# A change to a kernel

A Trainium2 kernel in Tile. Each change is traced through the code before it is run; then its result is given, and at the end why.

## The inputs

From the reference program:

~~~python
D_MODEL = 1024
BATCH = 1
SEQ = 512
DEPTH = 2
HEAD_DIM = 64
N_BRANCH = 4
BRANCH_WIDTH = D_MODEL // N_BRANCH
POOL_WINDOWS = (2, 4, 8, 16)
N_POOL_GROUPS = len(POOL_WINDOWS)
POOL_GROUP = BRANCH_WIDTH // N_POOL_GROUPS
CONV_K = 3
MOBA_HEADS = BRANCH_WIDTH // HEAD_DIM
MOBA_BLOCK = 256
MOBA_TOPK = 3
MOBA_Q_CHUNK = 64
FOX_HEADS = BRANCH_WIDTH // HEAD_DIM
FOX_Q_BLOCK = 128
D_FF = 4 * D_MODEL
ROPE_THETA = 500000.0
ROPE_DIM = HEAD_DIM // 4
ALPHA = (2 * DEPTH) ** 0.25
BETA = (8 * DEPTH) ** -0.25
LN_EPS = 1e-5
FORGET_BIAS_INIT = 2.0
IN_SPLIT_WIDTHS = (BRANCH_WIDTH,) * 10 + (FOX_HEADS, N_BRANCH * D_MODEL)
IN_WIDTH = 10 * BRANCH_WIDTH + FOX_HEADS + N_BRANCH * D_MODEL
FORGET_COL0 = 10 * BRANCH_WIDTH
kernel_name = "hybrid_parallel_pool_conv_moba_fox_block"
_drawn_inputs = setup_inputs
def setup_inputs(seed: int = 0) -> dict:
    key = jax.random.key(seed)
    ks = jax.random.split(key, 24)
    f32 = jnp.float32
    nrm = lambda k, shape, s: jax.random.normal(k, shape, f32) * s
    x = jax.random.normal(ks[0], (BATCH, SEQ, D_MODEL), f32)
    c = jax.random.normal(ks[1], (BATCH, D_MODEL), f32)
    offsets = jax.random.randint(ks[2], (BATCH, 1), 0, 1024, dtype=jnp.int32)
    positions = jnp.arange(SEQ, dtype=jnp.int32)[None, :] + offsets
    w_ada = nrm(ks[3], (DEPTH, D_MODEL, 6 * D_MODEL), D_MODEL ** -0.5)
    b_ada = nrm(ks[4], (DEPTH, 6 * D_MODEL), 0.01)
    w_in = nrm(ks[5], (DEPTH, D_MODEL, IN_WIDTH), D_MODEL ** -0.5)
    b_in_raw = nrm(ks[6], (DEPTH, IN_WIDTH), 0.01)
    forget_b = FORGET_BIAS_INIT + nrm(ks[7], (DEPTH, FOX_HEADS), 0.1)
    b_in = jnp.concatenate([b_in_raw[:, :FORGET_COL0], forget_b,
                            b_in_raw[:, FORGET_COL0 + FOX_HEADS:]], axis=-1)
    w_pool = nrm(ks[8], (DEPTH, N_POOL_GROUPS, POOL_GROUP, POOL_GROUP), POOL_GROUP ** -0.5)
    pool_scale = 1.0 + nrm(ks[9], (DEPTH, BRANCH_WIDTH), 0.02)
    conv_w = nrm(ks[10], (DEPTH, CONV_K, BRANCH_WIDTH), CONV_K ** -0.5)
    w_branch = nrm(ks[11], (DEPTH, N_BRANCH, BRANCH_WIDTH, D_MODEL), BRANCH_WIDTH ** -0.5)
    w_o = nrm(ks[12], (DEPTH, D_MODEL, D_MODEL), BETA * D_MODEL ** -0.5)
    ln1_g = 1.0 + nrm(ks[13], (DEPTH, D_MODEL), 0.02)
    ln1_b = nrm(ks[14], (DEPTH, D_MODEL), 0.02)
    w_up = nrm(ks[15], (DEPTH, D_MODEL, D_FF), D_MODEL ** -0.5)
    b_up = nrm(ks[16], (DEPTH, D_FF), 0.01)
    w_down = nrm(ks[17], (DEPTH, D_FF, D_MODEL), BETA * D_FF ** -0.5)
    ln2_g = 1.0 + nrm(ks[18], (DEPTH, D_MODEL), 0.02)
    ln2_b = nrm(ks[19], (DEPTH, D_MODEL), 0.02)
    return {"x": x, "c": c, "positions": positions, "w_ada": w_ada, "b_ada": b_ada,
            "w_in": w_in, "b_in": b_in, "w_pool": w_pool, "pool_scale": pool_scale,
            "conv_w": conv_w, "w_branch": w_branch, "w_o": w_o, "ln1_g": ln1_g, "ln1_b": ln1_b,
            "w_up": w_up, "b_up": b_up, "w_down": w_down, "ln2_g": ln2_g, "ln2_b": ln2_b}
def setup_inputs(seed=0):
    import zlib
    import numpy as np
    out = dict(_drawn_inputs(seed))
    spreads = {}
    factors = {'b_ada': 3.251, 'pool_scale': 22.263, 'b_up': 8.0}
    for name, (base, spread) in spreads.items():
        noise = np.random.default_rng([zlib.crc32(name.encode()), seed]).standard_normal(out[name].shape)
        drawn = base * np.exp(spread * noise) if base else spread * noise
        out[name] = __import__('jax').numpy.asarray(drawn.astype(out[name].dtype))
    for name, factor in factors.items():
        out[name] = (out[name] * factor).astype(out[name].dtype)
    return out
~~~

## The kernel

This version passes the check below. Parts that the changes do not touch are left out, as marked.

~~~python
from contextlib import ExitStack
import concourse.bass as bass
import concourse.tile as tile
from concourse import mybir
from concourse._compat import with_exitstack
F32 = mybir.dt.float32
F32R = mybir.dt.float32r
BF16 = mybir.dt.bfloat16
I32 = mybir.dt.int32
AF = mybir.ActivationFunctionType
ALU = mybir.AluOpType
AX = mybir.AxisListType
PSUM = bass.MemoryType.PSUM
P = 128
D = 1024
T = 512
NT = T // P
KD = D // P
DEPTH = 2
FF = 4096
ALPHA = (2 * DEPTH) ** 0.25
EPS = 1e-5
C_MASK, C_TRI, C_ROT, C_IDENT, C_ICNT, C_IW, C_INV = 0, 128, 256, 384, 512, 544, 546
NCONST = 547
UNITS = 23
RAW_BUFS = 2
WHL_BUFS = 4
WHB_BUFS = 3
AW_BUFS = 2
T2_BUFS = 5
NH = 4
MOD_ACT = 2
O_OUTER = 4
D_OUTER = 28
GROUPS = [(0, 1), (1, 1), (2, 2), (4, 2), (6, 2)]
@with_exitstack
def decoder_kernel(ctx, tc, x, c, positions, w_ada, b_ada, w_in, b_in, w_pool, pool_scale, conv_w,
                   w_branch, w_o, ln1_g, ln1_b, w_up, b_up, w_down, ln2_g, ln2_b, consts, out):
    nc = tc.nc
    V, S, G, TE = nc.vector, nc.scalar, nc.gpsimd, nc.tensor
    cp = ctx.enter_context(tc.tile_pool(name="cp", bufs=1))
    up = ctx.enter_context(tc.tile_pool(name="up", bufs=UNITS))
    wp = ctx.enter_context(tc.tile_pool(name="wp", bufs=1))
    tp = ctx.enter_context(tc.tile_pool(name="tp", bufs=T2_BUFS))
    sp = ctx.enter_context(tc.tile_pool(name="sp", bufs=6))
    pp = ctx.enter_context(tc.tile_pool(name="pp", bufs=1, space=PSUM))
    cnt = [0]
    def nm(s):
        cnt[0] += 1
        return f"{s}_{cnt[0]}"
    def unit(shape=(P, 1024), dt=F32):
        return up.tile(list(shape), dt, tag="unit", name=nm("unit"))
    def t2(n=512, dt=F32):
        return tp.tile([P, n], dt, tag="t2", name=nm("t2"))
    def small(n=1, tag="s1"):
        return sp.tile([P, n], F32, tag=tag, name=nm("s"))
    PB = {"mm": 3, "br": 1, "S": 2, "tr": 2}
    def bank(tag):
        return pp.tile([P, 512], F32, tag=tag, name=nm("ps_" + tag), bufs=PB[tag])
    def rd(ap):
        return ap.bitcast(F32)
    def split(hi, lo, src):
        S.copy(hi, src)
        V.tensor_tensor(lo, src, rd(hi), op=ALU.subtract)
    def mm3(ps, wh, wl, ah, al, first, last):
        TE.matmul(ps, wh, ah, start=first, stop=False)
        TE.matmul(ps, wh, al, start=False, stop=False)
        TE.matmul(ps, wl, ah, start=False, stop=last)
    def load(dst, src):
        ins = nc.sync.dma_start(dst, src)
        if ordered[0]:
            tc.keep_in_program_order(ins)
            ordered[1] = ins.ins.name
        else:
            tc.add_manual_dep(ins.ins, ordered[1], mybir.DependencyInfo(
                mybir.DependencyClass.NoSync, mybir.DependencyReason.DATA), reason="after the start")
        return ins
    ordered = [True, None]
    later = []
    def flush_stores():
        while later:
            G.dma_start(*later.pop(0))
    c8 = cp.tile([KD, P], F32, name="c8")
    cst = cp.tile([P, NCONST], F32, name="cst")
    S.dma_start(c8, c[0].rearrange("(r p) -> r p", p=P))
    S.dma_start(cst, consts)
    xs = [unit() for _ in range(NT)]
    for i in range(NT):
        load(xs[i], x[0, i * P:(i + 1) * P, :])
    posi = t2(dt=I32)
    G.dma_start(posi, positions.broadcast_to([P, T]))
    ident = cst[:, C_IDENT:C_IDENT + P]
    mhalf = cp.tile([P, 1], F32, name="mhalf")
    G.memset(mhalf, -0.5)
    uT = wp.tile([P, KD, 2, T], F32R, name="uT")
    HALF = [slice(0, 512), slice(512, 1024)]
    scol, ccol = cp.tile([P, KD], F32, name="scol"), cp.tile([P, KD], F32, name="ccol")
    ps = bank("tr")
    TE.transpose(ps[:, :KD], c8, ident[:KD, :KD])
    V.tensor_copy(ccol, ps[:, :KD])
    S.activation(scol, ccol, AF.Tanh, scale=0.5)
    V.tensor_scalar(scol, scol, 1.0, 0.5, op0=ALU.add, op1=ALU.mult)
    V.tensor_tensor(scol, scol, ccol, op=ALU.mult)
    def mean_rstd(xt, sums):
        nmean, rstd = small(), small()
        if len(sums) == 2:
            V.tensor_scalar(nmean, sums[0], sums[1], -1.0 / D, op0=ALU.add, op1=ALU.mult)
        else:
            V.tensor_scalar(nmean, sums[0], -1.0 / D, None, op0=ALU.mult)
        S.activation(t2(1024, BF16), xt, AF.Square, bias=nmean, accum_out=rstd)
        return nmean, rstd
    def finish_rstd(rstd):
        V.tensor_scalar(rstd, rstd, 1.0 / D, EPS, op0=ALU.mult, op1=ALU.add)
        G.tensor_tensor(rstd, rstd, mhalf, op=ALU.pow)
    for xt in xs:
        st, mv, nb = small(12, "bn"), small(2, "mv"), small()
        for h in range(2):
            V.bn_stats(st[:, 6 * h:6 * h + 6], xt[:, HALF[h]])
        V.bn_aggr(mv, st.rearrange("p (a b) -> p a b", a=2))
        rstd = small()
        V.tensor_scalar(rstd, mv[:, 1:2], EPS, None, op0=ALU.add)
        G.tensor_tensor(rstd, rstd, mhalf, op=ALU.pow)
        V.tensor_scalar(nb, mv[:, 0:1], rstd, -1.0, op0=ALU.mult, op1=ALU.mult)
        S.activation(xt, xt, AF.Identity, bias=nb, scale=rstd)
    identb = cp.tile([P, P], BF16, name="identb")
    maskb = cp.tile([P, P], BF16, name="maskb")
    tri = cp.tile([P, P], F32R, name="tri")
    rot = cp.tile([P, P], F32R, name="rot")
    ones = cp.tile([P, P], F32R, name="ones")
    V.tensor_scalar(ones, ident, 0.0, 1.0, op0=ALU.mult, op1=ALU.add)
    V.tensor_copy(identb, ident)
    V.tensor_copy(maskb, cst[:, C_MASK:C_MASK + P])
    V.tensor_copy(tri, cst[:, C_TRI:C_TRI + P])
    V.tensor_copy(rot, cst[:, C_ROT:C_ROT + P])
    B_IN, B_GATE, B_UP, B_CONV, B_PS, B_ADA = 0, 18, 50, 82, 88, 90
    ADA_ROW = {0: B_ADA, 1: B_ADA + 8, 3: B_ADA + 16, 4: B_ADA + 24}
    cols, hgate, qbias, stage = [], [], [], []
    def bias_rows(l):
        st = unit()[:, 0:P]
        stage.append(st)
        def rows(dst, src, n):
            load(st[dst:dst + n, :], src.rearrange("(r p) -> r p", p=P))
        rows(B_ADA, b_ada[l, 0:2 * D], 16)
        rows(B_ADA + 16, b_ada[l, 3 * D:5 * D], 16)
        rows(B_IN, b_in[l, 0:2304], 18)
        rows(B_GATE, b_in[l, 2564:6660], 32)
        rows(B_UP, b_up[l], 32)
        load(st[B_CONV:B_CONV + 6, :], conv_w[l].rearrange("k (t p) -> (k t) p", p=P))
        rows(B_PS, pool_scale[l], 2)
    def bias_columns(l):
        st = stage[l]
        ps = bank("tr")
        n = B_ADA + 32
        TE.transpose(ps[:, :n], st[:n], ident[:n, :n])
        cl = cp.tile([P, n], F32, name=f"cols{l}")
        V.tensor_copy(cl, ps[:, :n])
        for ch in (1, 4):
            a = cl[:, ADA_ROW[ch]:ADA_ROW[ch] + KD]
            V.tensor_scalar(a, a, 1.0, None, op0=ALU.add)
        cols.append(cl)
        hg = cp.tile([P, 32], F32, name=f"hgate{l}")
        V.tensor_scalar(hg, cl[:, B_GATE:B_GATE + 32], 0.5, None, op0=ALU.mult)
        hgate.append(hg)
        qb = cp.tile([P, 18], F32, name=f"qb{l}")
        V.tensor_scalar(qb, cl[:, 0:18], 0.125, None, op0=ALU.mult)
        qbias.append(qb)
    dp = ctx.enter_context(tc.tile_pool(name="dp", bufs=1, space=bass.MemoryType.DRAM))
    xmid = dp.tile([2, T, D], F32, name="xmid")
    csd = dp.tile([P, 2, T], F32, name="csd")
    def rotary_tables(cossin):
        COS, SIN = cossin[:, 0], cossin[:, 1]
        ang, kk = t2(), t2()
        V.tensor_copy(ang, posi)
        V.tensor_scalar(ang, ang, cst[:, C_INV:C_INV + 1], None, op0=ALU.mult)
        MAGIC = 12582912.0
        V.tensor_scalar(kk, ang, 0.15915494309189535, MAGIC, op0=ALU.mult, op1=ALU.add)
        V.tensor_scalar(kk, kk, MAGIC, None, op0=ALU.subtract)
        for part in (6.28125, 0.0019350051879882812, 3.0199159819812327e-07):
            V.scalar_tensor_tensor(ang, kk, -part, ang, op0=ALU.mult, op1=ALU.add)
        V.tensor_scalar(ang, ang, 3.1415925, -3.1415925, op0=ALU.min, op1=ALU.max)
        S.activation(SIN, ang, AF.Sin)
        S.activation(kk, ang, AF.Sin, scale=0.5)
        V.tensor_tensor(kk, kk, kk, op=ALU.mult)
        V.tensor_scalar(COS, kk, -2.0, 1.0, op0=ALU.mult, op1=ALU.add)
        G.dma_start(csd, cossin)
    adac = [[None] * 6 for _ in range(DEPTH)]
    gate_row = [[None] * 6 for _ in range(DEPTH)]
    def ada_cols(l, ch, t0, hl, n, ps, c0, act=False):
        for t in range(n):
            for a in range(2):
# ... lines 191 to 198 left out
    def ada_chunk(l, ch):
        acc = unit()
        gate = ch in (2, 5)
        if gate:
            G.memset(acc, 0.0)
            load(acc[0:1, :], b_ada[l:l + 1, ch * D:(ch + 1) * D])
        for h in range(2):
            for k in range(KD):
                aw = wp.tile([P, 512], F32, tag="aw", name=nm("aw"), bufs=AW_BUFS)
                c0 = ch * D + h * 512
                load(aw, w_ada[l, k * P:(k + 1) * P, c0:c0 + 512])
                a = acc[:, h * 512:h * 512 + 512]
                if k == 0 and not gate:
                    V.tensor_scalar(a, aw, scol[:, 0:1], None, op0=ALU.mult)
                else:
                    V.scalar_tensor_tensor(a, aw, scol[:, k:k + 1], a, op0=ALU.mult, op1=ALU.add)
                yield
        hl = [unit((P, 2, 512), F32R) for _ in range(2)]
        for h in range(2):
            split(hl[h][:, 0], hl[h][:, 1], acc[:, h * 512:h * 512 + 512])
        if gate:
            row = unit()
            for h in range(2):
                ps = bank("br")
                TE.matmul(ps, ones, hl[h][:, 0], start=True, stop=False)
                TE.matmul(ps, ones, hl[h][:, 1], start=False, stop=True)
                S.copy(row[:, h * 512:h * 512 + 512], ps)
            gate_row[l][ch] = row
        else:
            ps = bank("br")
            adac[l][ch] = cp.tile([P, KD], F32, name=f"ada{l}_{ch}")
            for h in range(2):
                ada_cols(l, ch, 4 * h, hl[h], 4, ps, 8 * h)
    pending = []
    def ada_step(n=1):
        for _ in range(n):
            while pending:
                try:
                    next(pending[0])
                    break
                except StopIteration:
                    pending.pop(0)
    def ada_flush():
        while pending:
            ada_step()
    def norm_tail(xt, grow, gb, bb, ps):
        sums = [small(), small()]
        for h in range(2):
            cs = HALF[h]
            V.tensor_tensor(ps[h], ps[h], grow[:, cs], op=ALU.mult)
            V.scalar_tensor_tensor(xt[:, cs], xt[:, cs], ALPHA, ps[h], op0=ALU.mult, op1=ALU.add,
                                   accum_out=sums[h])
        nmean, rstd = mean_rstd(xt, sums)
        t = unit()
        V.scalar_tensor_tensor(t, xt, nmean, gb, op0=ALU.add, op1=ALU.mult)
# ... lines 254 to 259 left out
        return sums
    def modulate(l, sc, sh, xt, sums, i):
        nmean, rstd = mean_rstd(xt, sums)
        finish_rstd(rstd)
        V.tensor_tensor(nmean, nmean, rstd, op=ALU.mult)
# ... lines 265 to 284 left out
    def load_raw(shape, parts, tag="raw"):
        raw = wp.tile([P] + list(shape), F32, tag=tag, name=nm(tag), bufs=RAW_BUFS)
        for dst, src in parts:
# ... lines 288 to 290 left out
    def whl(shape):
        return wp.tile([P] + list(shape), F32R, tag="whl", name=nm("whl"), bufs=WHL_BUFS)
    def kcols(w, c0, n):
        return w[:, c0:c0 + n].rearrange("(k p) m -> p k m", p=P)
    def col_weights(w, c0, n=256):
        raw = load_raw((KD, n), [(lambda r: r, kcols(w, c0, n))])
        for j in range(n // P):
            t = whl((2, KD, P))
            split(t[:, 0], t[:, 1], raw[:, :, j * P:(j + 1) * P])
            yield t
    def project(w, tiles, evac, nh):
        heads = []
        for ci, c0 in enumerate(tiles):
            for j, t in enumerate(col_weights(w, c0)):
                idx = 2 * ci + j
                if idx < nh:
                    ps = bank("mm" if idx < PB["mm"] else "br")
                    for k in range(KD):
                        mm3(ps[:, 0:256], t[:, 0, k], t[:, 1, k], uT[:, k, 0, 0:256], uT[:, k, 1, 0:256],
                            k == 0, k == KD - 1)
                    heads.append((idx, ps, t))
                    if len(heads) == nh:
                        for i2, p2, tt in heads:
                            for k in range(KD):
                                mm3(p2[:, 256:512], tt[:, 0, k], tt[:, 1, k], uT[:, k, 0, 256:512],
                                    uT[:, k, 1, 256:512], k == 0, k == KD - 1)
                            evac(i2, p2)
                else:
                    ps = bank("mm")
                    for k in range(KD):
                        mm3(ps, t[:, 0, k], t[:, 1, k], uT[:, k, 0], uT[:, k, 1], k == 0, k == KD - 1)
                    evac(idx, ps)
                if idx >= nh + 1:
                    flush_stores()
                ada_step(ada_rate[0])
    ada_rate = [2]
    def evac_split(dst, ps, bias):
        S.activation(dst[:, 0], ps, AF.Identity, bias=bias)
        V.scalar_tensor_tensor(dst[:, 1], ps, bias, rd(dst[:, 0]), op0=ALU.add, op1=ALU.subtract)
    def token_values(l, c0, n):
        w = w_in[l]
        vb = sp.tile([P, 260], F32, tag="vb", name=nm("vb"), bufs=2)
        load(vb[:, :n], b_in[l:l + 1, c0:c0 + n].broadcast_to([P, n]))
        raw = load_raw((KD, n), [(lambda r: r, kcols(w, c0, n))])
        th, tl = whl((KD, n)), whl((KD, n))
        split(th, tl, raw)
        vh, vl = unit((P, NT, 256), F32R), unit((P, NT, 256), F32R)
        z = None
        if n > 256:
            z = small(16, "z")
        for i in range(NT):
            ps = bank("mm")
            cs = slice(i * P, (i + 1) * P)
            for k in range(KD):
                mm3(ps[:, :n], uT[:, k, 0, cs], uT[:, k, 1, cs], th[:, k], tl[:, k], k == 0, k == KD - 1)
            vt = t2()
            V.tensor_tensor(vt[:, :n], ps[:, :n], vb[:, :n], op=ALU.add)
            split(vh[:, i], vl[:, i], vt[:, 0:256])
            if z is not None:
                V.tensor_copy(z[:, 4 * i:4 * i + 4], vt[:, 256:260])
        return vh, vl, z
    def attention(qs, ks, vh, vl, bias):
        ys = []
        for pr in range(2):
            y = unit((P, 2, T), F32R)
            ys.append(y)
            for hh in range(2):
                h = 2 * pr + hh
                hp = slice(64 * hh, 64 * hh + 64)
                vs = slice(P * pr, P * pr + P)
                pta = unit((P, 2, 2, 256), F32R)
                ptb = [unit((P, 4, 256), F32R) for _ in range(2)]
                pts = [[pta[:, a], ptb[a]] for a in range(2)]
                for a in range(2):
                    G.memset(rd(pts[a][0][:, 1, 0:P]), 0.0)
                    G.memset(rd(pts[a][1][:, 3, 0:P]), 0.0)
                for i in range(NT):
                    nv = P * (i + 1)
                    n = max(256, nv)
                    qc = slice(i * P, (i + 1) * P)
                    sps = bank("S")
                    TE.matmul(sps[:, :n], qs[pr][hp, 0, qc], ks[pr][hp, 0, :n], start=True, stop=False)
                    TE.matmul(sps[:, qc], identb, maskb, start=False, stop=False)
                    if bias is not None:
                        hb = slice(32 * h, 32 * h + 32)
                        TE.matmul(sps[:, :n], bias[0][hb, qc], bias[1][hb, :n], start=False, stop=False,
                                  tile_position=(32 * h, 0))
                    TE.matmul(sps[:, :n], qs[pr][hp, 0, qc], ks[pr][hp, 1, :n], start=False, stop=False)
                    TE.matmul(sps[:, :n], qs[pr][hp, 1, qc], ks[pr][hp, 0, :n], start=False, stop=True)
                    mx, sm = small(), small()
                    V.reduce_max(mx, sps[:, :nv], axis=AX.X, negate=True)
                    pr_ = t2()
                    S.activation(pr_[:, :nv], sps[:, :nv], AF.Exp, bias=mx, accum_out=sm)
                    V.reciprocal(sm, sm)
                    V.tensor_scalar(pr_[:, :nv], pr_[:, :nv], sm, None, op0=ALU.mult)
                    tps = bank("tr")
                    for j in range(i + 1):
                        TE.transpose(tps[:, j * P:(j + 1) * P], pr_[:, j * P:(j + 1) * P], ident)
                    oc = slice((i % 2) * P, (i % 2) * P + P)
                    src = tps[:, :nv].rearrange("p (j q) -> p j q", q=P)
                    split(pts[0][i // 2][:, 0:i + 1, oc], pts[1][i // 2][:, 0:i + 1, oc], src)
                av = bank("mm")
                for half in range(2):
                    nj = 2 * half + 2
                    oc = slice(256 * half, 256 * half + 256)
                    for j in range(nj):
                        mm3(av[:, oc], vh[:, j, vs], vl[:, j, vs], pts[0][half][:, j], pts[1][half][:, j],
                            j == 0, j == nj - 1)
                split(y[hp, 0], y[hp, 1], av[hp, :])
        return ys
    def forget_rows(z):
        mn, e, s, s2, acc = (small(16, "lf") for _ in range(5))
        V.tensor_scalar(mn, z, 0.0, None, op0=ALU.min)
        S.activation(e, z, AF.Abs)
        S.activation(e, e, AF.Exp, scale=-1.0)
        V.tensor_scalar(s, e, 2.0, None, op0=ALU.add)
        V.reciprocal(s, s)
        V.tensor_tensor(s, s, e, op=ALU.mult)
        V.tensor_tensor(s2, s, s, op=ALU.mult)
        V.tensor_scalar(acc, s2, 1.0 / 15, None, op0=ALU.mult)
        for q in (13, 11, 9, 7, 5, 3):
            V.scalar_tensor_tensor(acc, acc, 1.0 / q, s2, op0=ALU.add, op1=ALU.mult)
        V.scalar_tensor_tensor(acc, acc, 1.0, s, op0=ALU.add, op1=ALU.mult)
        V.scalar_tensor_tensor(acc, acc, -2.0, mn, op0=ALU.mult, op1=ALU.add)
        lh = sp.tile([P, 16], F32R, tag="lh", name=nm("lh"), bufs=2)
        ll = sp.tile([P, 16], F32R, tag="lh", name=nm("ll"), bufs=2)
        V.tensor_copy(lh, acc)
        V.tensor_tensor(ll, acc, rd(lh), op=ALU.subtract)
        ps = bank("br")
        for i in range(NT):
            for j in range(i + 1):
                for a, lx in enumerate((lh, ll)):
                    TE.matmul(ps[:, 4 * i:4 * i + 4], tri if j == i else ones, lx[:, 4 * j:4 * j + 4],
                              start=(j == 0 and a == 0), stop=(j == i and a == 1))
        cum = small(16, "lf")
        V.tensor_copy(cum, ps[:, 0:16])
        ch = sp.tile([P, 16], F32R, tag="lh", name=nm("ch"), bufs=2)
        V.tensor_copy(ch, cum)
        c4 = cum.rearrange("p (i h) -> p i h", h=4)
        h4 = rd(ch).rearrange("p (i h) -> p i h", h=4)
        stg = unit((P, 2, NT, 4, 32))
        stq, stk = stg[:, 0], stg[:, 1]
        G.memset(stg, 0.0)
        G.memset(stq[:, :, :, 2:4], 1.0)
        G.memset(stk[:, :, :, 0:2], 1.0)
        V.tensor_copy(stq[:, :, :, 0], h4)
        V.tensor_tensor(stq[:, :, :, 1], c4, h4, op=ALU.subtract)
        V.tensor_scalar(stk[:, :, :, 2], stq[:, :, :, 0], -1.0, None, op0=ALU.mult)
        V.tensor_scalar(stk[:, :, :, 3], stq[:, :, :, 1], -1.0, None, op0=ALU.mult)
        res = unit((P, 2, T), F32R)
        for a in range(2):
            ps = bank("tr")
            for i in range(NT):
                TE.transpose(ps[:, i * P:(i + 1) * P], stg[:, a, i].rearrange("p h c -> p (h c)"), ident)
            S.copy(res[:, a], ps)
        return res[:, 0], res[:, 1]
    def bcast(row):
        b = unit()
        load(b, row.broadcast_to([P, 1024]))
        return b
    def out_project(w, nk, n_outer, act, finish, g_row, b_row, xsrc):
        accs = []
        for tags in (("tr", "tr"), ("S", "S"), ("mm", "mm"), ("mm", "br")):
            accs.append([bank(t) for t in tags])
        def block(k, i, ah, al, wh, wl):
            cs = slice(i * P, (i + 1) * P)
# ... lines 457 to 459 left out
        held = []
        raw = None
# ... lines 462 to 487 left out
    def first_projection(w, tiles, evac):
        n = 2 * len(tiles)
        banks = [bank(t) for t in ("mm", "mm", "mm", "br", "S", "S")[:n]]
        adac[0][0], adac[0][1] = cp.tile([P, KD], F32, name="ada0_0"), cp.tile([P, KD], F32, name="ada0_1")
        wts = [None] * KD
        def load_ada(k0, g):
            kp = 4 // g
            aw = [unit((P, kp, 2, g * P)) for _ in range(2 * g)]
            for a, t in enumerate(aw):
                for q in range(2):
                    load(t[:, :, q], kcols(w_ada[0, kp * P * a:kp * P * (a + 1)], q * D + k0 * P, g * P))
            return aw
        def load_rows(k):
            raw = unit((P, n // 2, 256))
            a = 0
            while a < n // 2:
                b = a + 1
                while b < n // 2 and tiles[b] == tiles[b - 1] + 256:
                    b += 1
                load(raw[:, a:b].rearrange("p a m -> p (a m)"),
                     w[k * P:(k + 1) * P, tiles[a]:tiles[b - 1] + 256])
                a = b
            return raw
        def ada_first(k0, g, aw):
            kp = 4 // g
            both = unit((P, 2, 2 * g * P))
            for kk in range(KD):
                src = aw[kk // kp][:, kk % kp].rearrange("p q m -> p (q m)")
                acc = both[:, kk % 2]
                if kk < 2:
                    V.tensor_scalar(acc, src, scol[:, kk:kk + 1], None, op0=ALU.mult)
                else:
                    V.scalar_tensor_tensor(acc, src, scol[:, kk:kk + 1], acc, op0=ALU.mult, op1=ALU.add)
            V.tensor_tensor(both[:, 0], both[:, 0], both[:, 1], op=ALU.add)
            return both[:, 0]
        def ada_sums(k0, g, acc):
            hl = unit((P, 2, 2 * g * P), F32R)
            split(hl[:, 0], hl[:, 1], acc)
            ps = bank("tr")
            for q in range(2):
                ada_cols(0, q, k0, hl[:, :, q * g * P:(q + 1) * g * P], g, ps, 2 * g * q, True)
        def prepare(k, raw):
            ps = bank("tr")
            for i in range(NT):
                TE.transpose(ps[:, i * P:(i + 1) * P], xs[i][:, k * P:(k + 1) * P], ident)
            v = t2()
            S.activation(v, ps, AF.Identity, bias=adac[0][0][:, k:k + 1], scale=adac[0][1][:, k:k + 1])
            split(uT[:, k, 0], uT[:, k, 1], v)
            wts[k] = whl((2, n // 2, 256))
            split(wts[k][:, 0], wts[k][:, 1], raw)
        def products(k):
            for m in range(n):
                ms = slice((m % 2) * P, (m % 2) * P + P)
                mm3(banks[m], wts[k][:, 0, m // 2, ms], wts[k][:, 1, m // 2, ms], uT[:, k, 0], uT[:, k, 1],
                    k == 0, k == KD - 1)
        raws = [None] * KD
        def loads(k):
            raws[k] = load_rows(k)
            return load_ada(k, 1)
        aws = [loads(0)]
        bias_rows(0)
        bias_columns(0)
        aws.append(loads(1))
        accs = [ada_first(0, 1, aws[0])]
        for k in range(-2, KD):
            if 0 <= k < KD - 1:
                products(k)
            if k + 3 < KD:
                if len(aws) < min(KD, k + 5):
                    aws.append(loads(len(aws)))
                accs.append(ada_first(k + 3, 1, aws[k + 3]))
            if k + 2 < KD:
                ada_sums(k + 2, 1, accs[k + 2])
                prepare(k + 2, raws[k + 2])
        rotary_tables(cossin)
        products(KD - 1)
        for m in range(n):
            evac(m, banks[m])
    for l in range(DEPTH):
        pending += [ada_chunk(l, ch) for ch in (2, 3, 4)]
        qk = [None] * 4
        def rotary_evac(idx, ps):
            scale = 0.125 if idx < 2 else 1.0
            b = (qbias[l] if idx < 2 else cols[l])[:, 8 + idx:9 + idx]
            qf = t2()
            S.activation(qf, ps, AF.Identity, bias=b, scale=scale)
            tmp = unit((P, 2, T), F32R)
            split(tmp[:, 0], tmp[:, 1], qf)
            rp = bank("S")
            TE.matmul(rp, rot, tmp[:, 0], start=True, stop=False)
            TE.matmul(rp, rot, tmp[:, 1], start=False, stop=True)
            a = t2()
            V.tensor_tensor(a, rp, SIN, op=ALU.mult)
            V.tensor_tensor(qf, qf, COS, op=ALU.mult)
            V.tensor_tensor(qf, qf, a, op=ALU.add)
            q = unit((P, 2, T), F32R)
            split(q[:, 0], q[:, 1], qf)
            qk[idx] = q
        cossin = unit((P, 2, T))
        COS, SIN = cossin[:, 0], cossin[:, 1]
        if l:
            load(cossin, csd)
        if l == 0:
            first_projection(w_in[l], [1024, 1280], rotary_evac)
            ordered[0] = False
            bias_rows(1)
            bias_columns(1)
        else:
            project(w_in[l], [1024, 1280], rotary_evac, NH)
        vh, vl, _ = token_values(l, 1536, 256)
        y_moba = attention(qk[0:2], qk[2:4], vh, vl, None)
        cl = cols[l]
        y_pool = [None, None]
        def pool_evac(idx, ps):
            pe = t2(528)
            G.memset(pe[:, 0:16], 0.0)
            pv = pe[:, 16:528]
            S.activation(pv, ps, AF.Identity, bias=cl[:, idx:idx + 1])
            cur, w = pe, 1
            sums = {}
# ... lines 608 to 666 left out
        def gates(n, ys):
            for dp in range(4):
                raw = load_raw((KD, 256), [(lambda r: r, kcols(w_in[l], 2564 + n * D + dp * 256, 256))])
                rawb = load_raw((2, 256), [(lambda r: r, w_branch[l, n, :, dp * 256:dp * 256 + 256]
                                            .rearrange("(k p) m -> p k m", p=P))], "rawb")
                for j in range(2):
                    d = 2 * dp + j
                    t = whl((2, KD, P))
                    split(t[:, 0], t[:, 1], raw[:, :, j * P:(j + 1) * P])
                    tb = wp.tile([P, 2, 2, P], F32R, tag="whb", name=nm("whb"), bufs=WHB_BUFS)
                    split(tb[:, 0], tb[:, 1], rawb[:, :, j * P:(j + 1) * P])
                    ps = bank("mm")
                    for k in range(KD):
                        mm3(ps, t[:, 0, k], t[:, 1, k], uT[:, k, 0], uT[:, k, 1], k == 0, k == KD - 1)
                    tg = t2()
                    S.activation(tg, ps, AF.Tanh, bias=hgate[l][:, n * KD + d:n * KD + d + 1], scale=0.5)
                    bp = bank("br")
                    for k in range(2):
                        mm3(bp, tb[:, 0, k], tb[:, 1, k], ys[k][:, 0], ys[k][:, 1], k == 0, k == 1)
                    m = merged[dp][:, j]
                    if n == 0:
                        V.scalar_tensor_tensor(m, tg, 1.0, bp, op0=ALU.add, op1=ALU.mult)
                    else:
                        V.scalar_tensor_tensor(tg, tg, 1.0, bp, op0=ALU.add, op1=ALU.mult)
                        V.tensor_tensor(m, m, tg, op=ALU.add)
                    if n == 3:
                        hl = unit((P, 2, T), F32R)
                        S.activation(hl[:, 0], m, AF.Identity, scale=0.5)
                        V.scalar_tensor_tensor(hl[:, 1], m, 0.5, rd(hl[:, 0]), op0=ALU.mult, op1=ALU.subtract)
                        mhl[d] = hl
                    ada_step(ada_rate[0])
        gates(0, y_pool)
        fqk = [None] * 4
        def fox_evac(idx, ps):
            q = unit((P, 2, T), F32R)
            if idx < 2:
                qf = t2()
                S.activation(qf, ps, AF.Identity, bias=qbias[l][:, 14 + idx:15 + idx], scale=0.125)
                split(q[:, 0], q[:, 1], qf)
            else:
                evac_split(q, ps, cl[:, 14 + idx:15 + idx])
            fqk[idx] = q
        vh, vl, z = token_values(l, 2304, 260)
        cqk = forget_rows(z)
        project(w_in[l], [1792, 2048], fox_evac, 0)
        y_fox = attention(fqk[0:2], fqk[2:4], vh, vl, cqk)
        gates(1, y_conv)
        gates(2, y_moba)
        gates(3, y_fox)
        ada_flush()
        pending += [ada_chunk(l, 5)] + ([ada_chunk(l + 1, 0), ada_chunk(l + 1, 1)] if l + 1 < DEPTH else [])
        def finish1(i, xt, rows, ps):
            st = norm_tail(xt, gate_row[l][2], *rows, ps)
            later.append((xmid[0, i * P:(i + 1) * P, :], xt))
            modulate(l, 4, 3, xt, st, i)
        out_project(w_o[l], KD, O_OUTER, lambda k: (mhl[k][:, 0], mhl[k][:, 1]), finish1,
                    ln1_g[l:l + 1, :], ln1_b[l:l + 1, :], x[0] if l == 0 else xmid[1])
        hts = [unit((P, 2, T)) for _ in range(FF // P // 2)]
        def up_evac(idx, ps):
# ... lines 726 to 730 left out
        def h_hl(k):
            t = unit((P, 2, T), F32R)
            split(t[:, 0], t[:, 1], hts[k // 2][:, k % 2])
            return t[:, 0], t[:, 1]
        def finish2(i, xt, rows, ps):
            last = l + 1 == DEPTH
            st = norm_tail(xt, gate_row[l][5], *rows, ps)
# ... lines 738 to 744 left out
_INS = ["x", "c", "positions", "w_ada", "b_ada", "w_in", "b_in", "w_pool", "pool_scale", "conv_w",
# ... lines 746 to 749 left out
    cst = np.zeros((P, NCONST), np.float32)
# ... lines 751 to 760 left out
    for idx in range(2):
# ... lines 762 to 769 left out
def kernel(**inputs):
# ... lines 771 to 775 left out
    for name in _INS:
        a = np.ascontiguousarray(inputs[name])
        arrays[f"in_{name}_dram"] = a
        args.append(nc.dram_tensor(f"in_{name}_dram", a.shape, mybir.dt.from_np(a.dtype), kind="ExternalInput").ap())
    cst = _constants()
    arrays["in_consts_dram"] = cst
    args.append(nc.dram_tensor("in_consts_dram", cst.shape, F32, kind="ExternalInput").ap())
    args.append(nc.dram_tensor("out_0_dram", (1, T, D), F32, kind="ExternalOutput").ap())
# ... lines 784 to 788 left out
~~~

## The check

Each version is built for the chip and then run in the instruction-level simulator with its race detector on. The run must end, and the outputs must be finite and agree with the reference within bounds. A version can fail by a data race, a semaphore race, a deadlock, NaN or inf, wrong values, a read of memory that it has not written, or a refusal by the build. The simulator fills memory that was never written with NaN and refuses most reads of bytes that still belong to an earlier tile. Tile gives a tile its slot at its first write; tiles of one tag take their slots in the order in which the code first writes them, while other ready work may be reordered; a deadlock over slots is found when the kernel is built.

## Change 1, to the kernel above

~~~diff
--- before.py
+++ after.py
@@ -20,19 +20,25 @@
 FF = 4096
 ALPHA = (2 * DEPTH) ** 0.25
 EPS = 1e-5
-C_MASK, C_TRI, C_ROT, C_IDENT, C_ICNT, C_IW, C_INV = 0, 128, 256, 384, 512, 544, 546
+C_IDENT, C_ICNT, C_IW, C_INV, C_MASK, C_TRI, C_ROT = 0, 128, 160, 162, 163, 291, 419
 NCONST = 547
-UNITS = 23
+NKEPT = 163
+UNITS = 24
 RAW_BUFS = 2
 WHL_BUFS = 4
-WHB_BUFS = 3
+WHB_BUFS = 2
 AW_BUFS = 2
 T2_BUFS = 5
 NH = 4
+ATT_RATE = 2
+ATT_RATE2 = 2
 MOD_ACT = 2
 O_OUTER = 4
 D_OUTER = 28
 GROUPS = [(0, 1), (1, 1), (2, 2), (4, 2), (6, 2)]
+START = [(t[0], int(t[1])) for t in (
+    "x0 x1 L0 x2 x3 b0 L1 L2 N0 n1 A0 N2 n3 A1 S0 P0 L3 A2 S1 P1 M0 L4 S2 A3 P2 M1 P3 M2 S3 A4 P4 M3 P5 M4 S4 "
+    "P6 M5 P7 M6 R0 M7").split()]
 @with_exitstack
 def decoder_kernel(ctx, tc, x, c, positions, w_ada, b_ada, w_in, b_in, w_pool, pool_scale, conv_w,
                    w_branch, w_o, ln1_g, ln1_b, w_up, b_up, w_down, ln2_g, ln2_b, consts, out):
@@ -81,12 +87,11 @@
         while later:
             G.dma_start(*later.pop(0))
     c8 = cp.tile([KD, P], F32, name="c8")
-    cst = cp.tile([P, NCONST], F32, name="cst")
+    cst = cp.tile([P, NKEPT], F32, name="cst")
+    cst2 = t2()[:, 0:NCONST - NKEPT]
     S.dma_start(c8, c[0].rearrange("(r p) -> r p", p=P))
-    S.dma_start(cst, consts)
-    xs = [unit() for _ in range(NT)]
-    for i in range(NT):
-        load(xs[i], x[0, i * P:(i + 1) * P, :])
+    S.dma_start(cst, consts[:, 0:NKEPT])
+    S.dma_start(cst2, consts[:, NKEPT:NCONST])
     posi = t2(dt=I32)
     G.dma_start(posi, positions.broadcast_to([P, T]))
     ident = cst[:, C_IDENT:C_IDENT + P]
@@ -112,15 +117,22 @@
     def finish_rstd(rstd):
         V.tensor_scalar(rstd, rstd, 1.0 / D, EPS, op0=ALU.mult, op1=ALU.add)
         G.tensor_tensor(rstd, rstd, mhalf, op=ALU.pow)
-    for xt in xs:
-        st, mv, nb = small(12, "bn"), small(2, "mv"), small()
-        for h in range(2):
-            V.bn_stats(st[:, 6 * h:6 * h + 6], xt[:, HALF[h]])
-        V.bn_aggr(mv, st.rearrange("p (a b) -> p a b", a=2))
-        rstd = small()
-        V.tensor_scalar(rstd, mv[:, 1:2], EPS, None, op0=ALU.add)
-        G.tensor_tensor(rstd, rstd, mhalf, op=ALU.pow)
-        V.tensor_scalar(nb, mv[:, 0:1], rstd, -1.0, op0=ALU.mult, op1=ALU.mult)
+    def normalize(xt, by_act):
+        nb = small()
+        if by_act:
+            s0 = small()
+            S.activation(t2(1024, BF16), xt, AF.Identity, accum_out=s0)
+            nmean, rstd = mean_rstd(xt, [s0])
+            finish_rstd(rstd)
+            V.tensor_tensor(nb, nmean, rstd, op=ALU.mult)
+        else:
+            st, mv, rstd = small(12, "bn"), small(2, "mv"), small()
+            for h in range(2):
+                V.bn_stats(st[:, 6 * h:6 * h + 6], xt[:, HALF[h]])
+            V.bn_aggr(mv, st.rearrange("p (a b) -> p a b", a=2))
+            V.tensor_scalar(rstd, mv[:, 1:2], EPS, None, op0=ALU.add)
+            G.tensor_tensor(rstd, rstd, mhalf, op=ALU.pow)
+            V.tensor_scalar(nb, mv[:, 0:1], rstd, -1.0, op0=ALU.mult, op1=ALU.mult)
         S.activation(xt, xt, AF.Identity, bias=nb, scale=rstd)
     identb = cp.tile([P, P], BF16, name="identb")
     maskb = cp.tile([P, P], BF16, name="maskb")
@@ -128,10 +140,12 @@
     rot = cp.tile([P, P], F32R, name="rot")
     ones = cp.tile([P, P], F32R, name="ones")
     V.tensor_scalar(ones, ident, 0.0, 1.0, op0=ALU.mult, op1=ALU.add)
+    ones32 = cp.tile([P, 2], F32, name="ones32")
+    V.tensor_copy(ones32, rd(ones[:, 0:2]))
     V.tensor_copy(identb, ident)
-    V.tensor_copy(maskb, cst[:, C_MASK:C_MASK + P])
-    V.tensor_copy(tri, cst[:, C_TRI:C_TRI + P])
-    V.tensor_copy(rot, cst[:, C_ROT:C_ROT + P])
+    V.tensor_copy(maskb, cst2[:, C_MASK - NKEPT:C_MASK - NKEPT + P])
+    V.tensor_copy(tri, cst2[:, C_TRI - NKEPT:C_TRI - NKEPT + P])
+    V.tensor_copy(rot, cst2[:, C_ROT - NKEPT:C_ROT - NKEPT + P])
     B_IN, B_GATE, B_UP, B_CONV, B_PS, B_ADA = 0, 18, 50, 82, 88, 90
     ADA_ROW = {0: B_ADA, 1: B_ADA + 8, 3: B_ADA + 16, 4: B_ADA + 24}
     cols, hgate, qbias, stage = [], [], [], []
@@ -241,6 +255,21 @@
     def ada_flush():
         while pending:
             ada_step()
+    between = []
+    debt = [0.0]
+    def between_step(rate):
+        debt[0] += rate
+        while debt[0] >= 1.0:
+            debt[0] -= 1.0
+            while between:
+                try:
+                    next(between[0])
+                    break
+                except StopIteration:
+                    between.pop(0)
+    def between_flush():
+        while between:
+            between_step(1)
     def norm_tail(xt, grow, gb, bb, ps):
         sums = [small(), small()]
         for h in range(2):
@@ -323,6 +352,7 @@
                 if idx >= nh + 1:
                     flush_stores()
                 ada_step(ada_rate[0])
+                between_step(ATT_RATE)
     ada_rate = [2]
     def evac_split(dst, ps, bias):
         S.activation(dst[:, 0], ps, AF.Identity, bias=bias)
@@ -349,56 +379,72 @@
             if z is not None:
                 V.tensor_copy(z[:, 4 * i:4 * i + 4], vt[:, 256:260])
         return vh, vl, z
-    def attention(qs, ks, vh, vl, bias):
-        ys = []
+    def attention(qs, ks, vh, vl, bias, ys):
+        def logits(pr, hh, i):
+            h = 2 * pr + hh
+            hp = slice(64 * hh, 64 * hh + 64)
+            nv = P * (i + 1)
+            n = max(256, nv)
+            qc = slice(i * P, (i + 1) * P)
+            sps = bank("S")
+            TE.matmul(sps[:, :n], qs[pr][hp, 0, qc], ks[pr][hp, 0, :n], start=True, stop=False)
+            TE.matmul(sps[:, qc], identb, maskb, start=False, stop=False)
+            if bias is not None:
+                hb = slice(32 * h, 32 * h + 32)
+                TE.matmul(sps[:, :n], bias[0][hb, qc], bias[1][hb, :n], start=False, stop=False,
+                          tile_position=(32 * h, 0))
+            TE.matmul(sps[:, :n], qs[pr][hp, 0, qc], ks[pr][hp, 1, :n], start=False, stop=False)
+            TE.matmul(sps[:, :n], qs[pr][hp, 1, qc], ks[pr][hp, 0, :n], start=False, stop=True)
+            mx, sm = small(), small()
+            V.reduce_max(mx, sps[:, :nv], axis=AX.X, negate=True)
+            pr_ = t2()
+            S.activation(pr_[:, :nv], sps[:, :nv], AF.Exp, bias=mx, accum_out=sm)
+            V.reciprocal(sm, sm)
+            V.tensor_scalar(pr_[:, :nv], pr_[:, :nv], sm, None, op0=ALU.mult)
+            return pr_
+        def transpose(pts, i, pr_):
+            nv = P * (i + 1)
+            tps = bank("tr")
+            for j in range(i + 1):
+                TE.transpose(tps[:, j * P:(j + 1) * P], pr_[:, j * P:(j + 1) * P], ident)
+            oc = slice((i % 2) * P, (i % 2) * P + P)
+            src = tps[:, :nv].rearrange("p (j q) -> p j q", q=P)
+            split(pts[0][:, 0:i + 1, oc], pts[1][:, 0:i + 1, oc], src)
+        def values(pr, hh, half, pts, av):
+            nj = 2 * half + 2
+            vs = slice(P * pr, P * pr + P)
+            hp = slice(64 * hh, 64 * hh + 64)
+            oc = slice(256 * half, 256 * half + 256)
+            for j in range(nj):
+                mm3(av[:, oc], vh[:, j, vs], vl[:, j, vs], pts[0][:, j], pts[1][:, j], j == 0, j == nj - 1)
+            if half:
+                split(ys[pr][hp, 0], ys[pr][hp, 1], av[hp, :])
+        todo = []
         for pr in range(2):
-            y = unit((P, 2, T), F32R)
-            ys.append(y)
+            ys[pr] = unit((P, 2, T), F32R)
             for hh in range(2):
-                h = 2 * pr + hh
-                hp = slice(64 * hh, 64 * hh + 64)
-                vs = slice(P * pr, P * pr + P)
-                pta = unit((P, 2, 2, 256), F32R)
-                ptb = [unit((P, 4, 256), F32R) for _ in range(2)]
-                pts = [[pta[:, a], ptb[a]] for a in range(2)]
-                for a in range(2):
-                    G.memset(rd(pts[a][0][:, 1, 0:P]), 0.0)
-                    G.memset(rd(pts[a][1][:, 3, 0:P]), 0.0)
-                for i in range(NT):
-                    nv = P * (i + 1)
-                    n = max(256, nv)
-                    qc = slice(i * P, (i + 1) * P)
-                    sps = bank("S")
-                    TE.matmul(sps[:, :n], qs[pr][hp, 0, qc], ks[pr][hp, 0, :n], start=True, stop=False)
-                    TE.matmul(sps[:, qc], identb, maskb, start=False, stop=False)
-                    if bias is not None:
-                        hb = slice(32 * h, 32 * h + 32)
-                        TE.matmul(sps[:, :n], bias[0][hb, qc], bias[1][hb, :n], start=False, stop=False,
-                                  tile_position=(32 * h, 0))
-                    TE.matmul(sps[:, :n], qs[pr][hp, 0, qc], ks[pr][hp, 1, :n], start=False, stop=False)
-                    TE.matmul(sps[:, :n], qs[pr][hp, 1, qc], ks[pr][hp, 0, :n], start=False, stop=True)
-                    mx, sm = small(), small()
-                    V.reduce_max(mx, sps[:, :nv], axis=AX.X, negate=True)
-                    pr_ = t2()
-                    S.activation(pr_[:, :nv], sps[:, :nv], AF.Exp, bias=mx, accum_out=sm)
-                    V.reciprocal(sm, sm)
-                    V.tensor_scalar(pr_[:, :nv], pr_[:, :nv], sm, None, op0=ALU.mult)
-                    tps = bank("tr")
-                    for j in range(i + 1):
-                        TE.transpose(tps[:, j * P:(j + 1) * P], pr_[:, j * P:(j + 1) * P], ident)
-                    oc = slice((i % 2) * P, (i % 2) * P + P)
-                    src = tps[:, :nv].rearrange("p (j q) -> p j q", q=P)
-                    split(pts[0][i // 2][:, 0:i + 1, oc], pts[1][i // 2][:, 0:i + 1, oc], src)
-                av = bank("mm")
+                av = None
                 for half in range(2):
-                    nj = 2 * half + 2
-                    oc = slice(256 * half, 256 * half + 256)
-                    for j in range(nj):
-                        mm3(av[:, oc], vh[:, j, vs], vl[:, j, vs], pts[0][half][:, j], pts[1][half][:, j],
-                            j == 0, j == nj - 1)
-                split(y[hp, 0], y[hp, 1], av[hp, :])
-        return ys
-    def forget_rows(z):
+                    if half:
+                        pts = [unit((P, 4, 256), F32R) for _ in range(2)]
+                    else:
+                        pta = unit((P, 2, 2, 256), F32R)
+                        pts = [pta[:, 0], pta[:, 1]]
+                    for a in range(2):
+                        G.memset(rd(pts[a][:, 2 * half + 1, 0:P]), 0.0)
+                    for i in (2 * half, 2 * half + 1):
+                        pr_ = logits(pr, hh, i)
+                        while todo:
+                            todo.pop(0)()
+                        todo.append(lambda pts=pts, i=i, pr_=pr_: transpose(pts, i, pr_))
+                        if i % 2:
+                            if not half:
+                                av = bank("mm")
+                            todo.append(lambda pr=pr, hh=hh, half=half, pts=pts, av=av: values(pr, hh, half, pts, av))
+                        yield
+        while todo:
+            todo.pop(0)()
+    def forget_rows(z, cqk):
         mn, e, s, s2, acc = (small(16, "lf") for _ in range(5))
         V.tensor_scalar(mn, z, 0.0, None, op0=ALU.min)
         S.activation(e, z, AF.Abs)
@@ -416,7 +462,8 @@
         ll = sp.tile([P, 16], F32R, tag="lh", name=nm("ll"), bufs=2)
         V.tensor_copy(lh, acc)
         V.tensor_tensor(ll, acc, rd(lh), op=ALU.subtract)
-        ps = bank("br")
+        yield
+        ps = bank("S")
         for i in range(NT):
             for j in range(i + 1):
                 for a, lx in enumerate((lh, ll)):
@@ -437,13 +484,15 @@
         V.tensor_tensor(stq[:, :, :, 1], c4, h4, op=ALU.subtract)
         V.tensor_scalar(stk[:, :, :, 2], stq[:, :, :, 0], -1.0, None, op0=ALU.mult)
         V.tensor_scalar(stk[:, :, :, 3], stq[:, :, :, 1], -1.0, None, op0=ALU.mult)
+        yield
         res = unit((P, 2, T), F32R)
         for a in range(2):
             ps = bank("tr")
             for i in range(NT):
                 TE.transpose(ps[:, i * P:(i + 1) * P], stg[:, a, i].rearrange("p h c -> p (h c)"), ident)
             S.copy(res[:, a], ps)
-        return res[:, 0], res[:, 1]
+            cqk[a] = res[:, a]
+            yield
     def bcast(row):
         b = unit()
         load(b, row.broadcast_to([P, 1024]))
@@ -521,11 +570,17 @@
             V.tensor_tensor(both[:, 0], both[:, 0], both[:, 1], op=ALU.add)
             return both[:, 0]
         def ada_sums(k0, g, acc):
-            hl = unit((P, 2, 2 * g * P), F32R)
-            split(hl[:, 0], hl[:, 1], acc)
             ps = bank("tr")
             for q in range(2):
-                ada_cols(0, q, k0, hl[:, :, q * g * P:(q + 1) * g * P], g, ps, 2 * g * q, True)
+                for t in range(g):
+                    m = q * g + t
+                    TE.matmul(ps[:, 2 * m:2 * m + 2], acc[:, m * P:(m + 1) * P], ones32, start=True, stop=True)
+                b = cols[0][:, ADA_ROW[q] + k0:ADA_ROW[q] + k0 + g]
+                src = ps[:, 2 * q * g:2 * (q + 1) * g].rearrange("p (t a) -> p t a", a=2)[:, :, 0]
+                if g == 1:
+                    S.activation(adac[0][q][:, k0:k0 + 1], src, AF.Identity, bias=b)
+                else:
+                    V.tensor_tensor(adac[0][q][:, k0:k0 + g], src, b, op=ALU.add)
         def prepare(k, raw):
             ps = bank("tr")
             for i in range(NT):
@@ -540,27 +595,41 @@
                 ms = slice((m % 2) * P, (m % 2) * P + P)
                 mm3(banks[m], wts[k][:, 0, m // 2, ms], wts[k][:, 1, m // 2, ms], uT[:, k, 0], uT[:, k, 1],
                     k == 0, k == KD - 1)
-        raws = [None] * KD
-        def loads(k):
-            raws[k] = load_rows(k)
-            return load_ada(k, 1)
-        aws = [loads(0)]
-        bias_rows(0)
-        bias_columns(0)
-        aws.append(loads(1))
-        accs = [ada_first(0, 1, aws[0])]
-        for k in range(-2, KD):
-            if 0 <= k < KD - 1:
-                products(k)
-            if k + 3 < KD:
-                if len(aws) < min(KD, k + 5):
-                    aws.append(loads(len(aws)))
-                accs.append(ada_first(k + 3, 1, aws[k + 3]))
-            if k + 2 < KD:
-                ada_sums(k + 2, 1, accs[k + 2])
-                prepare(k + 2, raws[k + 2])
-        rotary_tables(cossin)
-        products(KD - 1)
+        raws, aws, accs = [None] * KD, [], []
+        def loads(gi):
+            k0, g = GROUPS[gi]
+            for k in range(k0, k0 + g):
+                raws[k] = load_rows(k)
+            aws.append(load_ada(k0, g))
+        def first(gi):
+            accs.append(ada_first(*GROUPS[gi], aws[gi]))
+        def load_x(i):
+            load(xs[i], x[0, i * P:(i + 1) * P, :])
+        xs = [unit() for _ in range(NT)]
+        for step in START:
+            f, i = step
+            if f == "x":
+                load_x(i)
+            elif f == "L":
+                loads(i)
+            elif f == "n":
+                normalize(xs[i], False)
+            elif f == "N":
+                normalize(xs[i], True)
+            elif f == "A":
+                first(i)
+            elif f == "S":
+                ada_sums(*GROUPS[i], accs[i])
+            elif f == "b":
+                bias_rows(0)
+                bias_columns(0)
+            elif f == "P":
+                prepare(i, raws[i])
+            elif f == "M":
+                products(i)
+            elif f == "R":
+                rotary_tables(cossin())
+        ordered[0] = False
         for m in range(n):
             evac(m, banks[m])
     for l in range(DEPTH):
@@ -577,25 +646,43 @@
             TE.matmul(rp, rot, tmp[:, 0], start=True, stop=False)
             TE.matmul(rp, rot, tmp[:, 1], start=False, stop=True)
             a = t2()
+            COS, SIN = cs_[0][:, 0], cs_[0][:, 1]
             V.tensor_tensor(a, rp, SIN, op=ALU.mult)
             V.tensor_tensor(qf, qf, COS, op=ALU.mult)
             V.tensor_tensor(qf, qf, a, op=ALU.add)
             q = unit((P, 2, T), F32R)
             split(q[:, 0], q[:, 1], qf)
             qk[idx] = q
-        cossin = unit((P, 2, T))
-        COS, SIN = cossin[:, 0], cossin[:, 1]
+        fqk = [None] * 4
+        def fox_evac(idx, ps):
+            q = unit((P, 2, T), F32R)
+            if idx < 2:
+                qf = t2()
+                S.activation(qf, ps, AF.Identity, bias=qbias[l][:, 14 + idx:15 + idx], scale=0.125)
+                split(q[:, 0], q[:, 1], qf)
+            else:
+                evac_split(q, ps, cl[:, 14 + idx:15 + idx])
+            fqk[idx] = q
+        def first_evac(idx, ps):
+            if idx < 4:
+                rotary_evac(idx, ps)
+            else:
+                fox_evac(idx - 4, ps)
+        cs_ = []
+        def cossin():
+            cs_.append(unit((P, 2, T)))
+            return cs_[0]
         if l:
-            load(cossin, csd)
+            load(cossin(), csd)
         if l == 0:
-            first_projection(w_in[l], [1024, 1280], rotary_evac)
-            ordered[0] = False
+            first_projection(w_in[l], [1024, 1280, 1792], first_evac)
             bias_rows(1)
             bias_columns(1)
         else:
-            project(w_in[l], [1024, 1280], rotary_evac, NH)
+            project(w_in[l], [1024, 1280, 1792], first_evac, NH)
         vh, vl, _ = token_values(l, 1536, 256)
-        y_moba = attention(qk[0:2], qk[2:4], vh, vl, None)
+        y_moba, y_fox = [None, None], [None, None]
+        between.append(attention(qk[0:2], qk[2:4], vh, vl, None, y_moba))
         cl = cols[l]
         y_pool = [None, None]
         def pool_evac(idx, ps):
@@ -695,23 +782,18 @@
                         V.scalar_tensor_tensor(hl[:, 1], m, 0.5, rd(hl[:, 0]), op0=ALU.mult, op1=ALU.subtract)
                         mhl[d] = hl
                     ada_step(ada_rate[0])
+                    between_step(ATT_RATE2)
+        between_flush()
+        vh, vl, z = token_values(l, 2304, 260)
+        cqk = [None, None]
+        between.append(forget_rows(z, cqk))
         gates(0, y_pool)
-        fqk = [None] * 4
-        def fox_evac(idx, ps):
-            q = unit((P, 2, T), F32R)
-            if idx < 2:
-                qf = t2()
-                S.activation(qf, ps, AF.Identity, bias=qbias[l][:, 14 + idx:15 + idx], scale=0.125)
-                split(q[:, 0], q[:, 1], qf)
-            else:
-                evac_split(q, ps, cl[:, 14 + idx:15 + idx])
-            fqk[idx] = q
-        vh, vl, z = token_values(l, 2304, 260)
-        cqk = forget_rows(z)
-        project(w_in[l], [1792, 2048], fox_evac, 0)
-        y_fox = attention(fqk[0:2], fqk[2:4], vh, vl, cqk)
+        between_flush()
+        project(w_in[l], [2048], lambda i, ps: fox_evac(i + 2, ps), 0)
+        between.append(attention(fqk[0:2], fqk[2:4], vh, vl, cqk, y_fox))
         gates(1, y_conv)
         gates(2, y_moba)
+        between_flush()
         gates(3, y_fox)
         ada_flush()
         pending += [ada_chunk(l, 5)] + ([ada_chunk(l + 1, 0), ada_chunk(l + 1, 1)] if l + 1 < DEPTH else [])
~~~

### Trace

1. Hunks in order.
- Constants: column offsets reordered, `NKEPT = 163`, `UNITS` 23→24, `WHB_BUFS` 3→2, new `START` list.
- `cst` shrinks to 163 columns, `cst2` (384 columns) takes a "t2" slot; the x loads move.
- `normalize`, with a new ScalarE path.
- `ones32`; `maskb`, `tri`, `rot` read `cst2`.
- `between_step`/`between_flush`, stepped from `project` and `gates`.
- `attention` becomes a generator; `transpose` and `values` are deferred; tags "S", "tr", "mm", "t2", "unit", "s1".
- `forget_rows` becomes a generator; bank "br"→"S".
- `ada_sums`: fp32 matmul against `ones32`.
- `first_projection` follows `START`, n = 6 banks.
- `cossin()` is lazy; fox queries join the first projection.
- Fox values, `forget_rows` and fox attention move among the `gates` calls.

2. Constants. Offsets: ident 0–127, icnt 128–159, iw 160–161, inv 162, mask 163–290, tri 291–418, rot 419–546, total 547. In `cst2` the slices are 0:128, 128:256, 256:384, inside 384 ≤ 512. `C_INV` = 162 lies inside `cst`. The body of `_constants` is left out; the diff does not change it.

3. SBUF change per partition. One unit adds 4096 B. A "whb" slot of 2·2·128·4 = 2048 B goes. `cst` drops from 2188 B to 652 B, 1536 B less. `ones32` adds 8 B plus padding. Net about +520 B. The "whl" tile `(2, 3, 256)` is 6144 B, below the 8320 B of `whl((KD, 260))`. `unit((P, 3, 256))` is 3072 B. For g = 2, `unit((P, 2, 2, 256))` and `unit((P, 2, 512))` are 4096 B each, equal to the slot. The total cannot be formed with pool tiles left out.

4. Shapes for g = 2. `kp` = 2, four `aw` tiles, `aw[kk // 2][:, kk % 2]` covers kk 0..7. `acc` is 512 wide with q major, so `m = q * g + t` selects columns q·256 + t·128. The matmul gives `acc[:, block].T @ ones32`, the partition sum, in columns 2m and 2m+1. Each has `start=True, stop=True`. The Trainium skill, PSUM page, states that such a start clears bits, not data, so the earlier columns remain readable. `src[:, :, 0]` is [P, g], as is `b`; `cols[0]` already holds the +1 for ch 1 from step `b0`. Both matmul operands are fp32 in SBUF, and the VectorE add has one PSUM input.

5. Order in `START`. P0 follows N0, n1, N2, n3, S0. P1 follows S1. P2 and P3 follow S2 (k 2–3), P4 and P5 follow S3, P6 and P7 follow S4. Each A follows its L, each M its P. R0 appends to `cs_` before the evacs read `cs_[0]`. In `normalize(…, True)`, `mean_rstd(xt, [s0])` yields −mean and the centred sum of squares; `nb = nmean * rstd` has the right sign.

6. PSUM at the start. The six banks are mm×3, br×1, S×2, all first written at M0 and held to their evac. "tr" serves `ada_sums` and `prepare`, each read straight away. The evac loop runs `for m in range(n): evac(m, banks[m])`.

7. Question: does `rotary_evac` get a bank? For m = 0, `first_evac` calls `rotary_evac`, which holds `rp = bank("S")` and `TE.matmul(rp, rot, tmp[:, 0], …)`. `PB["S"]` = 2. Both slots belong to `banks[4]` and `banks[5]`, from `("mm", "mm", "mm", "br", "S", "S")[:n]` with n = 2·3 = 6. Before the change n was 4 and "S" was empty. Now `rp` of m = 0 needs the release of `banks[4]` or `banks[5]`, whose only readers are in `fox_evac(0)` and `fox_evac(1)`, written later in the code.

8. Can those later readers run first? Tile may reorder ready work, but tiles of one tag are first written in code order. `fox_evac(idx)` with idx < 2 reads the bank through `qf = t2()` and `S.activation(qf, ps, …, scale=0.125)`, the first write of a "t2" tile. The "t2" first writes in code order over the evac loop:
- m = 0: qf0 (activation), a0 (`V.tensor_tensor(a, rp, SIN, op=ALU.mult)`)
- m = 1..3: qf1, a1, qf2, a2, qf3, a3
- m = 4: fox qf4; m = 5: fox qf5.

The first write of qf4 must come after that of a0.

9. The cycle. a0's write reads `rp`. `rp`'s first write needs an "S" slot. An "S" slot frees only after the write of qf4 or qf5, the sole reader of its bank for idx 0 and 1; the `evac_split` branch applies to idx ≥ 2 only. Both writes stand behind a0 through a3 in the "t2" order. Free "t2" slots (5) do not help, since the constraint is the order within the tag. No line gives `rp` another tag, and `PB` is untouched. The chain a0 → rp0 → release of `banks[4]` → qf4 → a0 closes on itself: a slot deadlock, found at build.

10. Layer 1, `project` with six outputs and NH = 4. idx 0..2 take "mm", idx 3 "br", idx 4 and 5 take "mm" after the head evacs; "S" stays free for `rp`. `between` is empty there, having been flushed before `gates(3)`.

11. Deferred attention. `av = bank("mm")` is first written in `values` half 0 and completed two yields later, while `project` or `gates` rotate through the other two "mm" slots. Half 1's `start=True` clears bits after half 0's group has stopped, and columns 0:256 keep their data. `pr_` lives across one yield as one of five "t2" slots. The memsets cover block 1 (half 0) and block 3 (half 1), columns 0:128, the blocks that i = 0 and i = 2 leave unwritten. The last `todo` runs on the `next` after yield 16; `gates(1)` alone takes 8 × 2 steps. `y_moba` is flushed before `gates(0)`, `y_fox` before `gates(3)`.

12. `forget_rows`. Its "S" bank is read by `V.tensor_copy(cum, ps[:, 0:16])` before the second yield. `cqk` is filled by the time of the flush preceding fox attention. The `bias is not None` test holds for the list. Unit pressure grows, since fqk[0:2] live from the start and vh, vl live through `gates(0)`; the count needs `merged` and the conv tiles, which are left out.

13. Weighing. Step 9 is certain from printed lines and independent of schedule, and it arises while the kernel is built, before any simulation. A space refusal (step 3, about +520 B) and a unit-slot shortage (step 12) are possible only; the latter would also be a deadlock. The forecast is a deadlock at build over the "S" banks in the layer-0 evacuation.

Verdict before the run: it deadlocks (chance of passing: 6 in 100).

### Result

The version deadlocked.

~~~text
DeadlockException: Deadlock detected!
Tile aw_177_984 (needed by I-985, InstDMACopy from kernel.py::76) is waiting for a slot of tag 'aw' of pool 'wp' (bufs=2); all of that tag's slots are held by aw_150_879, aw_151_882.
Tile vb_1168_7279 (needed by I-7280, InstDMACopy from kernel.py::76) is waiting for a slot of tag 'vb' of pool 'sp' (bufs=2); all of that tag's slots are held by vb_123_687, vb_306_1593.
Tile whb_360_1916 (needed by I-1917, InstTensorCopy from kernel.py::69) is waiting for a slot of tag 'whb' of pool 'wp' (bufs=2); all of that tag's slots are held by whb_324_1731, whb_348_1852.
Tile rawb_390_2107 (needed by I-2108, InstDMACopy from kernel.py::76) is waiting for a slot of tag 'rawb' of pool 'wp' (bufs=2); all of that tag's slots are held by rawb_358_1911, rawb_374_2009.
Tile ps_S_99_604 (needed by I-605, InstMatmult from kernel.py::646) is waiting for a slot of tag 'S' of pool 'pp' (bufs=2); all of that tag's slots are held by ps_S_8_112, ps_S_9_113.
Tile whl_192_1037 (needed by I-1038, InstTensorCopy from kernel.py::69) is waiting for a slot of tag 'whl' of pool 'wp' (bufs=4); all of that tag's slots are held by whl_125_691, whl_126_692, whl_138_815, whl_164_918.
Tile ps_mm_131_726 (needed by I-727, InstMatmult from kernel.py::72) is waiting for a slot of tag 'mm' of pool 'pp' (bufs=3); all of that tag's slots are held by ps_mm_129_697, ps_mm_5_109, ps_mm_6_110.
Tile raw_264_1390 (needed by I-1391, InstDMACopy from kernel.py::76) is waiting for a slot of tag 'raw' of pool 'wp' (bufs=2); all of that tag's slots are held by raw_191_1035, raw_226_1207.
If the tiles on a line above must be live at the same time, raise bufs= for their tag or give some of them another tag.
  line 866, in kernel: with tile.TileContext(nc) as tc:
~~~

## Trying a fix

Steps 7 to 9 found it: ps_S_99_604, first written by I-605 at kernel.py::646, is `rp`; its holders ps_S_8_112 and ps_S_9_113 are `banks[4]` and `banks[5]`. Evacuating those two first frees "S" and keeps the fox queries in the first projection.

~~~diff
--- before.py
+++ after.py
@@ -631,5 +631,5 @@
                 rotary_tables(cossin())
         ordered[0] = False
-        for m in range(n):
+        for m in (*range(NH, n), *range(NH)):
             evac(m, banks[m])
     for l in range(DEPTH):
~~~

With `NH` = 4 the order is 4, 5, 0, 1, 2, 3. The first two evacuations need only "t2" and "unit" slots, so both "S" banks are released before `rp`, and the "t2" order no longer opposes it. No slot is added. The two query units start slightly earlier. Remaining risks are a shortage of the 24 units or the "mm" banks in later stages, partly left out, which the first deadlock could have hidden; a pass is more likely than not. Chance of passing: 77 in 100.

The patched version passed the check.

The run confirms that putting banks 4 and 5 first ends the deadlock. It also shows that the space and unit doubts of the forecast are no fault under the check; the patched version was not run on a chip. The patch cures the fault for the check and adds no wait by hand. It gives up only the ascending evacuation: the rotary outputs now follow the two fox queries. Giving `rp` a bank of another tag was not tried.

## Why change 1 failed

The deciding rule is Tile's, as the check states it, not a skill page's: tiles of one tag are first written in code order, so a free slot does not let a later tile of the tag go ahead of an earlier one. Before the change the two tile columns made n = 4, which left "S" out of `banks`, so each `rp` found a slot there.

On a chip. The build stops while the instructions are being ordered, so no program exists and nothing reaches a chip.

The trace in hindsight. Steps 7 to 9 decided it, and they hold. Steps 2, 3 and 12 stopped at left-out lines (`_constants`, the SBUF total, the unit count), and step 11 assumed that the left-out pool and conv projections step `between`. The patched version differs only in the evacuation order and passes, so the two open doubts, space (4096 − 2048 − 1536 + 8 = 520 B more, before padding) and a unit-slot shortage, are no faults under the check. The fp32 `ones32` matmul of step 4 was not run on a chip.

To carry over. When a change holds more PSUM accumulators open at once, check whether their evacuation itself asks for a bank of a tag they now fill. If so, check that a holder can be read and released without that bank. A reader written later in the code may still run first, but not if it depends on that bank's result, or if a tile that it writes first stands, within its tag, behind one that waits for that bank.
